# A change to a kernel

A Trainium2 kernel in raw Bass. Each change is traced through the code before it is run; then its result is given, and at the end why.

## The inputs

From the reference program:

~~~python
D_MODEL = 1024
BATCH = 1
SEQ = 256
DEPTH = 1
CHUNK = 64
N_MEM = 256
NORM_EPS = 1e-6
SSD_WIDTH = D_MODEL
SSD_HEAD_DIM = 64
SSD_HEADS = SSD_WIDTH // SSD_HEAD_DIM
SSD_GROUPS = 4
SSD_STATE = 128
SSD_CONV = 4
SSD_CONV_DIM = SSD_WIDTH + 2 * SSD_GROUPS * SSD_STATE
LRU_WIDTH = D_MODEL
LRU_BLOCKS = 16
LRU_BLOCK_W = LRU_WIDTH // LRU_BLOCKS
LRU_CONV = 4
RG_C = 8.0
MIX_WIDTH = SSD_WIDTH + LRU_WIDTH
IN_PROJ = SSD_WIDTH + SSD_CONV_DIM + SSD_HEADS + 2 * LRU_WIDTH
X_HEADS = 4
X_HEAD_DIM = D_MODEL // X_HEADS
N_EXPERTS = 32
TOP_K = 4
D_FF = D_MODEL
SWIGLU_LIMIT = 7.0
SWIGLU_ALPHA = 1.702
MOE_BLOCK = 128
kernel_name = 'hybrid_ssd_rglru_memxattn_moe'
~~~

The reference program's inputs, by name, type and shape:

~~~text
x: float32 [1, 256, 1024]
mem: float32 [1, 256, 1024]
norm_mix: float32 [1, 1024]
w_in: float32 [1, 1024, 5136]
ssd_conv_w: float32 [1, 4, 2048]
ssd_conv_b: float32 [1, 2048]
ssd_dt_bias: float32 [1, 16]
ssd_a_log: float32 [1, 16]
ssd_d: float32 [1, 16]
ssd_norm: float32 [1, 1024]
lru_conv_w: float32 [1, 4, 1024]
lru_conv_b: float32 [1, 1024]
lru_wa: float32 [1, 16, 64, 64]
lru_ba: float32 [1, 1024]
lru_wx: float32 [1, 16, 64, 64]
lru_bx: float32 [1, 1024]
lru_lambda: float32 [1, 1024]
w_out: float32 [1, 2048, 1024]
norm_xattn: float32 [1, 1024]
norm_mem: float32 [1, 1024]
w_q: float32 [1, 1024, 1024]
w_kv: float32 [1, 1024, 2048]
w_o: float32 [1, 1024, 1024]
norm_moe: float32 [1, 1024]
w_router: float32 [1, 1024, 32]
b_router: float32 [1, 32]
w_gate_up: float32 [1, 32, 1024, 2048]
b_gate_up: float32 [1, 32, 2048]
w_down: float32 [1, 32, 1024, 1024]
b_down: float32 [1, 32, 1024]
norm_final: float32 [1024]
~~~

## The kernel

This version passes the check below. Parts that the changes do not touch are left out, as marked.

~~~python
from contextlib import ExitStack
import concourse.bass as bass
from concourse import mybir
F32 = mybir.dt.float32
F32R = mybir.dt.float32r
I32 = mybir.dt.int32
ALU = mybir.AluOpType
ACT = mybir.ActivationFunctionType
AX_X = mybir.AxisListType.X
P = 128
BANK = 512
D = 1024
S = 256
T = S // P
KT = D // P
EPS = 1e-6
HEADS = 16
# ... lines 18 to 22 left out
EXPERTS = 32
TOP_K = 4
SLOTS = 64
PAIRS = EXPERTS // 2
SPILLS = 16
# ... lines 28 to 30 left out
RING = 12
CHUNK_COLS = SLOT // KT
DENSE_RING = 3
WIDE = 4
UNITS = 3
# ... lines 36 to 47 left out
MISC_USES = ([("params", "dve")]
# ... lines 49 to 61 left out
MISC_AT = {name: n for n, (name, _) in enumerate(MISC_USES)}
def frees(who, name):
    return sum(e == who for _, e in MISC_USES[:MISC_AT[name] + 1])
def hybrid_trunk_kernel(nc, x, mem, norm_mix, w_in, ssd_conv_w, ssd_conv_b, ssd_dt_bias, ssd_a_log, ssd_d,
# ... lines 66 to 68 left out
    with ExitStack() as ctx:
        def sb(name, shape, dt=F32):
            return ctx.enter_context(nc.sbuf_tensor(name, shape, dt))
        def sem(name):
            return ctx.enter_context(nc.semaphore(name))
        with ExitStack() as early:
# ... lines 75 to 79 left out
            aT_hi, aT_lo = split("aT_hi", [P, KT, S]), split("aT_lo", [P, KT, S])
# ... lines 81 to 83 left out
        xbc = sb("xbc", [P, 16, S])
# ... lines 85 to 87 left out
        gain_row = sb("gain_row", [P, D])
# ... lines 89 to 91 left out
        before = sb("before", [P, P])
# ... lines 93 to 99 left out
        w_dt = sb("w_dt", [P, KT, HEADS])
        w_dt_hi, w_dt_lo = sb("w_dt_hi", [P, KT, HEADS], F32R), sb("w_dt_lo", [P, KT, HEADS], F32R)
        heads_bc = sb("heads_bc", [P, 3, HEADS])
        dtT = sb("dtT", [HEADS, S])
        d_col = sb("d_col", [P, KT])
        sp = sb("sp", [P, 8, 40])
        dt = sb("dt", [P, T, HEADS])
        dtA = sb("dtA", [P, T, HEADS])
        expA = sb("expA", [P, HEADS])
        lru_rate = sb("lru_rate", [P, KT])
        seg_bias = sb("seg_bias", [P, 3, HEADS])
# ... lines 111 to 113 left out
        lg = sb("lg", [P, T, EXPERTS])
        top8 = sb("top8", [P, T, 8])
        top_neg = sb("top_neg", [P, T])
        rest = sb("rest", [P, T, EXPERTS])
        sel = sb("sel", [P, T, EXPERTS])
        gsum = sb("gsum", [P, 2, T])
        rank_tab = sb("rank_tab", [P, T, EXPERTS + SPILLS + 2])
        gate_tab = sb("gate_tab", [P, T, EXPERTS + SPILLS + 2])
        spill_cols = sb("spill_cols", [EXPERTS, 8])
        one_hot = sb("one_hot", [EXPERTS, 2, SPILLS])
        rgT = sb("rgT", [EXPERTS, 2, S])
        spill_int = sb("spill_int", [1, SPILLS + 1], I32)
        tri = mask3[:, 0:P]
        ones = mask3[:, P:2 * P]
        def slot_view(n):
            return ring[:, n, :].rearrange("p (k s) -> p k s", k=KT)
        gg = slot_view(10)
        rb, ib = kT[:, :, :], v[:, :, :].rearrange("p t (k s) -> p (t k) s", s=S)
        xr, ab = xbc[:, 0:8, :], xbc[:, 8:16, :]
# ... lines 133 to 136 left out
        xsT, bcT = xbc[:, 0:8, :], xbc[:, 8:16, :]
        group_scale = xbc[:, 8:12, :]
        qT = xbc[:, 0:8, :]
        wr = junk[:, 0:KT * EXPERTS].rearrange("p (k e) -> p k e", k=KT)
        br = junk[:, KT * EXPERTS:(KT + 1) * EXPERTS]
        bd = scratch[:, 0:2048].rearrange("p (w j c) -> p w j c", w=2, j=KT)
# ... lines 143 to 149 left out
        put = scratch[:, 512:768]
        xsel = scratch[:, 768:1792].rearrange("p (k c) -> p k c", k=KT)
        g_sb, sig, u_sb = (scratch[:, 1792 + 512 * n:2304 + 512 * n] for n in range(3))
        act_sb = scratch[:, 3328:4352].rearrange("p (b c) -> p b c", b=2)
        actT = scratch[:, 4352:5376].rearrange("p (b j c) -> p b j c", b=2, j=4)
        y_sb = scratch[:, 5376:6400]
# ... lines 156 to 162 stand in the diff
        def misc_bank(name):
            return misc[:, MISC_AT[name] % 4, :]
# ... lines 165 to 172 stand in the diff
        half_used = sem("half_used")
        hi_made, lo_made = sem("hi_made"), sem("lo_made")
        norm_hi, dt_hi, dt_lo = sem("norm_hi"), sem("dt_hi"), sem("dt_lo")
        lru_hi, lru_split, ssd_hi, ssd_split, o_hi = (
            sem(n) for n in ("lru_hi", "lru_split", "ssd_hi", "ssd_split", "o_hi"))
        misc_filled = sem("misc_filled")
        misc_freed = {"dve": sem("misc_freed_dve"), "act": sem("misc_freed_act")}
        squared = {"dve": sem("squared_dve"), "act": sem("squared_act")}
        mean_made, root_made, rstd_made = sem("mean_made"), sem("root_made"), sem("rstd_made")
        normed = {"dve": sem("normed_dve"), "act": sem("normed_act")}
        dve_step = sem("dve_step")
        sp_step, sp_act = sem("sp_step"), sem("sp_act")
        dtA_made, seg_made, rate_made = sem("dtA_made"), sem("seg_made"), sem("rate_made")
        padded, pad_filled, tap_done, convolved = sem("padded"), sem("pad_filled"), sem("tap_done"), sem("convolved")
        wide_freed = sem("wide_freed")
        silu_made = sem("silu_made")
        decay_made, lru_poly, lru_root, lru_out = (sem(n) for n in ("decay_made", "lru_poly", "lru_root", "lru_out"))
        seg_exp, mt_made, power_made, ssd_root, ssd_out = (
            sem(n) for n in ("seg_exp", "mt_made", "power_made", "ssd_root", "ssd_out"))
        ssd_squares = sem("ssd_squares")
        h_added = sem("h_added")
        score_max, prob_exp, prob_made = sem("score_max"), sem("prob_exp"), sem("prob_made")
        logits_made, gate_exp, sel_made, spill_made, spill_filled, hot_made, tables_made = (
            sem(n) for n in ("logits_made", "gate_exp", "sel_made", "spill_made", "spill_filled", "hot_made",
                             "tables_made"))
        pick_made, pick_gate_made, picked, xsel_made = (
            sem(n) for n in ("pick_made", "pick_gate_made", "picked", "xsel_made"))
        g_made, sig_made, gu_freed, act_made = (sem(n) for n in ("g_made", "sig_made", "gu_freed", "act_made"))
        put_turned, put_made, act_turned, actT_made = (
            sem(n) for n in ("put_turned", "put_made", "act_turned", "actT_made"))
        y_made = {"dve": sem("y_made_dve"), "act": sem("y_made_act")}
        gated = sem("gated")
        combined = sem("combined")
        out_made, stored = sem("out_made"), sem("stored")
        def wait_misc_filled(eng, name):
            eng.wait_ge(misc_filled, MISC_AT[name] + 1)
        def wait_misc_free(pe, name):
            n = MISC_AT[name] - 4
            if n >= 0:
                name, who = MISC_USES[n]
                pe.wait_ge(misc_freed[who], frees(who, name))
        def slot_of(n):
            return n % RING
        def first(p):
            return isinstance(p, int) and p == 0
        def is_extra(p, n):
            return first(p) and RING <= n < RING + len(extra)
        def weights(p, n):
            return extra[n - RING] if is_extra(p, n) else ring[:, slot_of(n), :]
        def pair_landed(pe, p, n):
            if is_extra(p, n):
                pe.wait_ge(extra_landed[n - RING], 16)
                return
            slot = slot_of(n)
            fills = len(range(slot, DENSE, DENSE_RING)) if slot < DENSE_RING else 0
            if slot < len(extra) and not first(p):
                fills -= 1
            pe.wait_ge(ring_landed[slot], p * 32 + 16 * (fills + 1 + n // RING))
# ... lines 231 to 238 left out
        def _(sp_):
            def fill(slot, src):
                sp_.dma_start(slot_view(slot), src).then_inc(ring_landed[slot], 16)
            def rows(dst, at, src):
                sp_.dma_start(dst[at:at + src.shape[0], :], src).then_inc(params_landed, 16)
# ... lines 244 to 247 left out
            for at, w in ((BX, lru_bx), (LAM, lru_lambda), (SNORM, ssd_norm), (NMIX, norm_mix), (NX, norm_xattn),
                          (NMEM, norm_mem), (NMOE, norm_moe)):
                rows(rowsB, at - P, w[0].rearrange("(j p) -> j p", p=P))
            XR = 3 * D + HEADS
            def staged(c):
                sp_.wait_ge(lo_made, 2 * c + (2 - 2 * DENSE_RING))
# ... lines 254 to 260 stand in the diff
                for n in range(DENSE_RING):
                    staged(g * DENSE_RING + (8 + n))
                    fill((8 + n) % DENSE_RING, w_in_v[:, :, bass.ds(g * (DENSE_RING * CHUNK_COLS) + n * CHUNK_COLS,
                                                                    CHUNK_COLS)])
            rest_of_dense = ([w_kv_v[:, :, n * CHUNK_COLS:(n + 1) * CHUNK_COLS] for n in range(KV_CHUNKS)]
# ... lines 266 to 269 left out
            for c, src in enumerate(rest_of_dense, KV0):
                staged(c)
                fill(c % DENSE_RING, src)
            def expert_chunk(experts, n, dst, landed):
                if n < 2 * UP_CHUNKS:
                    e, c = experts[n // UP_CHUNKS], n % UP_CHUNKS
                    src = up_v[bass.ds(e, 1), c].rearrange("e p n -> p (e n)")
                else:
                    e, c = experts[n % 2], (n - 2 * UP_CHUNKS) // 2
                    dst = dst.rearrange("p (k n) -> p k n", k=2)
                    src = down_v[bass.ds(e, 1), c].rearrange("e p k n -> p (e k) n")
# ... lines 281 to 297 stand in the diff
                ring_chunk((0, 1), (DENSE + n) % DENSE_RING)
# ... lines 299 to 306 stand in the diff
            for n in range(RING + len(extra), PAIR_CHUNKS):
                used(sp_, 0, n - RING)
                ring_chunk((0, 1), n)
            def refill(p, experts, start=0):
# ... lines 311 to 319 stand in the diff
            sp_.wait_ge(tables_made, 1)
            spills = sp_.value_load(spill_int[0:1, SPILLS:SPILLS + 1], min_val=0, max_val=SPILLS // 2)
            with sp_.If(spills > 0):
                with sp_.Fori(0, spills) as j:
                    refill(j + PAIRS, [sp_.value_load(spill_int[0:1, bass.ds(j * 2 + b, 1)], min_val=0,
                                                      max_val=EXPERTS - 1) for b in range(2)])
            out_v = out[0].rearrange("(t p) d -> p t d", p=P)
            for t in range(T):
                for half in range(2):
                    at = slice(half * BANK, (half + 1) * BANK)
                    sp_.wait_ge(out_made, 2 * t + half + 1)
                    sp_.dma_start(out_v[:, t, at], xn[:, t, at]).then_inc(stored, 16)
            sp_.wait_ge(stored, 16 * 2 * T)
        @block.gpsimd
        def _(pool):
# ... lines 335 to 349 left out
                      allow_small_or_imprecise_dtypes=True).then_inc(consts_made, 1)
            pool.iota(spill_id[:, :], pattern=[[1, SPILLS]], base=0, channel_multiplier=0,
                      allow_small_or_imprecise_dtypes=True).then_inc(consts_made, 1)
            pool.iota(spill_base[:, :], pattern=[[SLOTS, SPILLS]], base=SLOTS, channel_multiplier=0,
                      allow_small_or_imprecise_dtypes=True).then_inc(consts_made, 1)
# ... lines 355 to 366 stand in the diff
                pool.tensor_tensor(w_lo[:, n % UNITS, :, :], slot_view(slot)[:, KH * half:KH * (half + 1), :],
                                   w_hi[:, n % UNITS, :, :], ALU.subtract).then_inc(lo_made, 1)
            ROUND = 2 * DENSE_RING
            with pool.Fori(0, 2 * DENSE // ROUND) as g:
                for n in range(ROUND):
                    make_lo(g * ROUND, n)
            for n in range(2 * DENSE % ROUND):
                make_lo(2 * DENSE // ROUND * ROUND, n)
# ... lines 375 to 380 stand in the diff
                return mem_sb, junk.rearrange("p (t d) -> p t d", t=T), mem_sb
            return h, xn, xn
        NORM_GAIN = {0: NMIX, 1: NMEM, 2: NX, 3: NMOE}
        def split_T(n):
            return (mT_hi, mT_lo) if n == 1 else (aT_hi, aT_lo)
        @block.scalar
        def _(act):
            h_v = x[0].rearrange("(t p) d -> p t d", p=P)
            act.dma_start(h[:, :, :], h_v).then_inc(x_landed, 16)
            act.dma_start(w_dt[:, :, :], w_in_v[:, :, 3 * D:3 * D + HEADS]).then_inc(heads_landed, 16)
            for n, w in enumerate((ssd_dt_bias, ssd_a_log, ssd_d)):
                act.dma_start(heads_bc[:, n, :], w[0:1, :].broadcast_to([P, HEADS])).then_inc(heads_landed, 16)
# ... lines 393 to 396 left out
            def norm_squares(n):
                src, sq, dst = norm_stage(n)
                for half in range(2):
                    if n >= 2:
                        act.wait_ge(h_added, 4 * (n - 2) + 2 * half + 1)
                    at = slice(half * BANK, (half + 1) * BANK)
# ... lines 403 to 415 left out
            def norm_turned(n):
                for b in range(4):
                    wait_misc_filled(act, f"norm{n}_{b}")
                    bank = misc_bank(f"norm{n}_{b}")
# ... lines 420 to 425 left out
            def make_hi(end):
                for u in range(units[0], end):
                    c, half = u // 2, u % 2
                    old = u - UNITS
                    if old >= 0:
                        act.wait_ge(half_used if old % 2 == 0 else chunk_used, old // 2 + 1)
                    act.wait_ge(ring_landed[c % DENSE_RING], 16 * (c // DENSE_RING + 1))
                    act.activation(w_hi[:, u % UNITS, :, :],
                                   slot_view(c % DENSE_RING)[:, KH * half:KH * (half + 1), :], ACT.Copy)\
                        .then_inc(hi_made, 1)
                units[0] = max(units[0], end)
            def bank_of(c):
                return wide[:, c % WIDE, :].rearrange("p (j s) -> p j s", j=2)
            def leave(c, dst, func, done):
                make_hi(2 * c + 5)
                act.wait_ge(chunk_used, c + 1)
                act.activation(dst, bank_of(c), func).then_inc(done, 1)
                if c not in (7, 19):
                    make_hi(2 * c + 6)
            act.wait_ge(consts_made, 5)
            act.wait_ge(x_landed, 16)
# ... lines 447 to 452 stand in the diff
            act.wait_ge(sp_step, 1)
            act.activation(sp[:, 2, :], sp[:, 1, :], ACT.Exp).then_inc(sp_act, 1)
            act.activation(expA[:, :], heads_bc[:, 1, :], ACT.Exp).then_inc(sp_act, 1)
            act.wait_ge(sp_step, 2)
            act.activation(sp[:, 4, :], sp[:, 3, :], ACT.Ln).then_inc(sp_act, 1)
            make_hi(UNITS + 1)
            def pad_copy(c, n):
                if n >= 2:
                    act.wait_ge(convolved, n - 1)
                leave(c, xpad[:, n % 2, :, 3:3 + S], ACT.Copy, pad_filled)
            act.wait_ge(padded, 1)
            for c in range(4):
                pad_copy(c, c)
            act.wait_ge(mem_landed, 16)
            norm_squares(1)
            for c in range(4, 8):
                if c == 5:
                    norm_scale(1)
                j = 2 * (c - 4)
                leave(c, gg[:, j:j + 2, :], ACT.Gelu_apprx_tanh, wide_freed)
            norm_turned(1)
            for j in range(KT):
                wait_misc_filled(act, f"lru{j}")
                bank = misc_bank(f"lru{j}")
                act.activation(rb[:, j, :], bank[:, 0:S], ACT.Sigmoid, bias=par[:, BA + j:BA + j + 1])
                act.activation(ib[:, j, :], bank[:, S:2 * S], ACT.Sigmoid, bias=par[:, BX + j:BX + j + 1])\
                    .then_inc(misc_freed["act"], 1)
            act.wait_ge(rate_made, 1)
            act.wait_ge(misc_freed["act"], frees("act", "lru7"))
            for j in range(KT):
                if j in (0, 3, 6):
                    make_hi(2 * 8 + 4 + j // 3)
                act.activation(ab[:, j, :], rb[:, j, :], ACT.Exp, scale=lru_rate[:, j:j + 1])
# ... lines 486 to 488 left out
            make_hi(2 * 9 + 6)
# ... lines 490 to 494 left out
            def silu(n):
                act.wait_ge(convolved, 4 + n + 1)
                act.activation(xbc[:, 2 * n:2 * n + 2, :], xbc[:, 2 * n:2 * n + 2, :], ACT.Silu).then_inc(silu_made, 1)
# ... lines 498 to 502 left out
            make_hi(2 * 20 + 5)
            act.wait_ge(seg_made, 1 + 1)
            act.activation(mt[:, 0, :, :], mt[:, 0, :, :], ACT.Exp).then_inc(seg_exp, 1)
            for q in range(KV_CHUNKS):
                if q == 0:
                    act.wait_ge(lru_out, 1)
                    act.activation(aT_hi[:, :, :], gg, ACT.Copy).then_inc(lru_hi, 1)
                dst = kT[:, 2 * q:2 * q + 2, :] if q < 4 else v[:, :, (q - 4) * CHUNK_COLS:(q - 3) * CHUNK_COLS]
                leave(KV0 + q, dst, ACT.Copy, wide_freed)
                if q + 1 < 8:
                    act.wait_ge(seg_made, q + 3)
                    act.activation(mt[:, (q + 1) % 2, :, :], mt[:, (q + 1) % 2, :, :], ACT.Exp).then_inc(seg_exp, 1)
# ... lines 515 to 517 left out
            for half in range(2):
                make_hi(2 * OUT0 + 6 + 2 * half)
                at = slice(KH * half, KH * (half + 1))
                act.wait_ge(ssd_out, half + 1)
                act.activation(mT_hi[:, at, :], zs[:, at, :], ACT.Copy).then_inc(ssd_hi, 1)
            make_hi(2 * Q0 + 2)
# ... lines 524 to 531 left out
            def prob_exps(hd):
# ... lines 533 to 538 left out
                last.then_inc(misc_freed["act"], 1)
# ... lines 540 to 544 left out
            def copy_out(name, dst):
                wait_misc_filled(act, name)
                act.activation(dst, misc_bank(name).rearrange("p (j s) -> p j s", j=2), ACT.Copy)\
                    .then_inc(misc_freed["act"], 1)
# ... lines 549 to 570 left out
            for b in (1, 3):
# ... lines 572 to 577 left out
                last.then_inc(misc_freed["act"], 1)
            for t in range(T):
                act.wait_ge(logits_made, t + 1)
                act.activation(rest[:, t, :], lg[:, t, :], ACT.Exp, bias=top_neg[:, t:t + 1]).then_inc(gate_exp, 1)
            preload(ACT.Sigmoid)
            def experts(p):
# ... lines 584 to 600 left out
            act.wait_ge(tables_made, 1)
            spills = act.value_load(spill_int[0:1, SPILLS:SPILLS + 1], min_val=0, max_val=SPILLS // 2)
# ... lines 603 to 606 left out
            for t in range(T):
                act.wait_ge(combined, spills + (PAIRS - 1 + t + 1))
# ... lines 609 to 613 left out
        def _(pe):
            def norm_turn(n):
# ... lines 616 to 618 left out
                for b in range(4):
                    name = f"norm{n}_{b}"
                    wait_misc_free(pe, name)
                    for j in range(2):
                        k = 2 * b + j
                        for t in range(T):
                            last = pe.transpose(misc_bank(name)[:, j * S + t * P:j * S + (t + 1) * P],
                                                dst[:, t, k * P:(k + 1) * P], ident[:, :])
                    last.then_inc(misc_filled, 1)
            def split_product(c, half, src, product, needs):
                u = 2 * c + half
                if needs:
                    pe.wait_ge(misc_freed["dve"], frees("dve", needs[half]))
                hi, lo = w_hi[:, u % UNITS, :, :], w_lo[:, u % UNITS, :, :]
# ... lines 633 to 640 left out
            def project_T(c, src, needs=None):
                def product(k, w, acts, first, last_pass):
                    for j in range(2):
                        last = pe.matmul(wide[:, c % WIDE, j * S:(j + 1) * S], w[:, j * P:(j + 1) * P], acts[:, k, :],
                                         start=(first and k == 0 and j == 0), stop=(last_pass and k == KT - 1),
                                         skip_group_check=True)
                    return last
                for half in range(2):
                    split_product(c, half, src, product, needs)
            def project_v(c, src):
                def product(k, w, acts, first, last_pass):
                    for t in range(T):
                        last = pe.matmul(wide[:, c % WIDE, t * S:(t + 1) * S], acts[:, k, t * P:(t + 1) * P], w,
                                         start=(first and k == 0 and t == 0), stop=(last_pass and k == KT - 1),
# ... lines 655 to 658 left out
            def project_rows(c, src, n, first_half, last_half, needs=None):
                def product(k, w, acts, first, last_pass):
                    at = n % 2 * CHUNK_COLS
                    for t in range(T):
                        last = pe.matmul(wide[:, 2 * t + n // 2, at:at + CHUNK_COLS], acts[:, k, t * P:(t + 1) * P], w,
                                         start=(first_half and n % 2 == 0 and first and k == 0),
                                         stop=(last_half and last_pass and k == KT - 1), skip_group_check=True)
                    return last
                for half in range(2):
                    split_product(c, half, src, product, needs)
            x_T, mem_T = (aT_hi, aT_lo), (mT_hi, mT_lo)
            lru_T, ssd_T, o_T = (aT_hi, aT_lo), (mT_hi, mT_lo), (mT_hi, mT_lo)
            pe.wait_ge(consts_made, CONSTS)
            pe.wait_ge(params_landed, 16 * 12)
            bank = misc_bank("params")
# ... lines 674 to 692 stand in the diff
                        last = pe.transpose(misc_bank("dt")[:, t * HEADS:(t + 1) * HEADS], dtT[:, t * P:(t + 1) * P],
                                            ident[0:HEADS, 0:HEADS])
                    last.then_inc(misc_filled, 1)
            for s in range(WIDE):
                pe.wait_ge(pad_filled, s + 1)
                in_chunk(1, s)
            wait_misc_free(pe, "cumsum")
            pe.wait_ge(dtA_made, 1)
            bank = misc_bank("cumsum")
            for t in range(T):
                pe.matmul(bank[:, t * HEADS:(t + 1) * HEADS], tri, dtA[:, t, :], start=True, stop=True)
            pe.matmul(bank[:, 2 * HEADS:3 * HEADS], ones, dtA[:, 0, :], start=True, stop=True).then_inc(misc_filled, 1)
# ... lines 705 to 707 left out
            for j in range(KT):
                wait_misc_free(pe, f"lru{j}")
                bank = misc_bank(f"lru{j}")
                for w in range(2):
                    last = pe.matmul(bank[:, w * S:(w + 1) * S], bd[:, w, j, :], xr[:, j, :], start=True, stop=True)
                last.then_inc(misc_filled, 1)
            for s in range(WIDE):
                pe.wait_ge(wide_freed, s + 1)
                in_chunk(2, s)
            for s in range(WIDE):
                pe.wait_ge(wide_freed, 4 + s + 1)
                in_chunk(3, s)
            for s in range(WIDE):
# ... lines 721 to 723 left out
            pe.wait_ge(misc_freed["dve"], frees("dve", "norm1_3"))
            project_T(KV0, mem_T)
            pe.wait_ge(silu_made, 4)
            for t in range(T):
                for half in range(2):
                    name = f"xdt{2 * t + half}"
                    wait_misc_free(pe, name)
                    for j in range(4):
                        last = pe.transpose(misc_bank(name)[:, j * P:(j + 1) * P],
                                            xsT[:, 4 * half + j, t * P:(t + 1) * P], ident[:, :])
                    last.then_inc(misc_filled, 1)
            def decay_rows(q):
                name = f"rows{q}"
                wait_misc_free(pe, name)
                for hh in range(2):
                    for t in range(T):
                        at = hh * S + t * P
                        last = pe.matmul(misc_bank(name)[:, at:at + P],
                                         dtA[:, t, 2 * q + hh:2 * q + hh + 1].broadcast_to([P, P]), tri,
                                         start=True, stop=True)
                last.then_inc(misc_filled, 1)
            def ssd_heads(q):
# ... lines 746 to 755 left out
                last.then_inc(misc_filled, 1)
            decay_rows(0)
            pe.wait_ge(silu_made, 8)
            for g in range(GROUPS):
# ... lines 760 to 762 left out
                pe.matmul(bank[:, S:S + P], bcT[:, g, P:S], bcT[:, GROUPS + g, P:S], start=True, stop=True)\
                    .then_inc(misc_filled, 1)
# ... lines 765 to 775 left out
            for n in range(2):
# ... lines 777 to 783 left out
                last.then_inc(misc_filled, 1)
# ... lines 785 to 792 left out
            def q_chunk(c):
                project_T(Q0 + c, x_T, ("norm2_1", "norm2_3") if c == 0 else None)
            def score(hd):
# ... lines 796 to 798 left out
                for t in range(T):
                    for k in range(2):
                        last = pe.matmul(misc_bank(name)[:, t * S:(t + 1) * S], qT[:, 2 * hd + k, t * P:(t + 1) * P],
                                         kT[:, 2 * hd + k, :], start=(k == 0), stop=(k == 1))
                last.then_inc(misc_filled, 1)
            def prob_turn(hd):
# ... lines 805 to 807 left out
                for m in range(T):
                    for t in range(T):
                        at = m * S + t * P
                        last = pe.transpose(misc_bank(name)[:, at:at + P], prob[:, hd, t, m * P:(m + 1) * P], ident[:, :])
                last.then_inc(misc_filled, 1)
            def attend(hd):
                name = f"o{hd}"
                wait_misc_free(pe, name)
                pe.wait_ge(misc_freed["act"], frees("act", f"probT{hd}"))
                for d in range(2):
                    for m in range(T):
                        at = (2 * hd + d) * P
                        last = pe.matmul(misc_bank(name)[:, d * S:(d + 1) * S], v[:, m, at:at + P], probT[:, hd, m, :],
                                         start=(m == 0), stop=(m == 1))
                last.then_inc(misc_filled, 1)
# ... lines 823 to 839 left out
            for n in range(4):
                project_rows(O0 + n, o_T, n, True, True, ("o1", "o3") if n == 0 else None)
            def start_sum(half):
                pe.wait_ge(h_added, 4 * T - 2 + 2 * half)
                for t in range(T):
# ... lines 845 to 854 stand in the diff
                    last = pe.matmul(misc_bank("logits")[:, t * EXPERTS:(t + 1) * EXPERTS], xT[:, k, t * P:(t + 1) * P],
                                     wr[:, k, :], start=(k == 0), stop=(k == KT - 1))
            last.then_inc(misc_filled, 1)
            wait_misc_free(pe, "rank")
            pe.wait_ge(sel_made, T)
            bank = misc_bank("rank")
            pe.matmul(bank[:, 0:EXPERTS], before[:, :], sel[:, 0, :], start=True, stop=True)
            pe.matmul(bank[:, EXPERTS:2 * EXPERTS], ones, sel[:, 0, :], start=True, stop=False)
            pe.matmul(bank[:, EXPERTS:2 * EXPERTS], before[:, :], sel[:, 1, :], start=False, stop=True)
            for t in range(T):
# ... lines 865 to 871 stand in the diff
                    for t in range(T):
                        last = pe.matmul(pair_ps[1][:, k * P:(k + 1) * P], xn[:, t, k * P:(k + 1) * P],
                                         pick[:, t, :], start=(t == 0), stop=(t == T - 1))
                last.then_inc(picked, 1)
            def combine(t):
# ... lines 877 to 881 left out
            def up_bias(p, b):
                ps = pair_ps[b]
                pe.wait_ge(bias_landed[b], p * 32 + 32)
                for n in range(2):
                    for half in range(2):
                        at = half * D + n * BANK
                        pe.matmul(ps[SLOTS * half:SLOTS * (half + 1), n * BANK:(n + 1) * BANK],
                                  ones[32 * b:32 * b + 1, 0:SLOTS], bias_up[32 * b:32 * b + 1, at:at + BANK],
                                  start=True, stop=False, skip_group_check=True)
            def gate_up(p, b):
                ps = pair_ps[b]
                for k in range(UP_CHUNKS):
                    chunk = UP_CHUNKS * b + k
                    pair_landed(pe, p, chunk)
                    for n in range(2):
                        for half in range(2):
                            at = half * D + n * BANK
# ... lines 899 to 914 left out
            def experts(p):
# ... lines 916 to 941 left out
                last.then_inc(bias_used, 1)
# ... lines 943 to 976 left out
            pe.wait_ge(tables_made, 1)
            with pe.Fori(1, PAIRS) as p:
                experts(p)
            spills = pe.value_load(spill_int[0:1, SPILLS:SPILLS + 1], min_val=0, max_val=SPILLS // 2)
# ... lines 981 to 983 left out
            pe.wait_ge(y_made["act"], spills + PAIRS)
            pe.wait_ge(y_made["dve"], spills + PAIRS)
            pe.wait_ge(put_made, spills + PAIRS)
# ... lines 987 to 989 left out
        def _(dve):
# ... lines 991 to 1015 left out
            def norm_turned(n):
                hi, lo = split_T(n)
                for b in range(4):
# ... lines 1019 to 1025 left out
                    last.then_inc(misc_freed["dve"], 1)
            def freed(ins):
                ins.then_inc(misc_freed["dve"], 1)
# ... lines 1029 to 1032 left out
            dve.wait_ge(misc_freed["dve"], 1)
            norm_turned(0)
            dve.wait_ge(dt_hi, 1)
            dve.tensor_tensor(w_dt_lo[:, :, :], w_dt[:, :, :], w_dt_hi[:, :, :], ALU.subtract).then_inc(dt_lo, 1)
            wait_misc_filled(dve, "dtT")
            freed(dve.tensor_copy(dtT[:, :], misc_bank("dtT")[0:HEADS, 0:S]))
# ... lines 1039 to 1045 left out
            dve.wait_ge(misc_freed["dve"], frees("dve", "dt"))
            dve.scalar_tensor_tensor(out=sp[:, 1, :], in0=sp[:, 0, :], scalar=-1.0, in1=sp[:, 0, :], op0=ALU.mult,
                                     op1=ALU.min).then_inc(sp_step, 1)
            dve.wait_ge(sp_act, 1)
            dve.tensor_scalar(sp[:, 3, :], sp[:, 2, :], 1.0, None, ALU.add).then_inc(sp_step, 1)
            dve.wait_ge(sp_step, 2)
# ... lines 1052 to 1055 left out
            dve.wait_ge(sp_act, 3)
# ... lines 1057 to 1061 left out
            dve.tensor_scalar(lru_rate[:, :], sp[:, 5, 32:40], -RG_C, None, ALU.mult).then_inc(rate_made, 1)
# ... lines 1063 to 1093 left out
            dve.tensor_copy(seg_bias[:, 1, :], bank[:, 2 * HEADS:3 * HEADS]).then_inc(dve_step, 1)
            steps[0] += 1
            dve.tensor_scalar(seg_bias[:, 0, :], bank[:, 0:HEADS], -1.0, None, ALU.mult)
            dve.tensor_scalar(seg_bias[:, 2, :], bank[:, HEADS:2 * HEADS], -1.0, None, ALU.mult).then_inc(misc_freed["dve"], 1)
            dve.wait_ge(misc_freed["dve"], frees("dve", "cumsum"))
# ... lines 1099 to 1103 left out
            dve.wait_ge(misc_filled, MISC_AT["norm0_3"] + 1)
# ... lines 1105 to 1124 left out
            def exponents(q):
# ... lines 1126 to 1139 left out
                last.then_inc(misc_freed["dve"], 1)
            def exponents_done(q):
                dve.wait_ge(misc_freed["dve"], frees("dve", f"rows{q}"))
                dve.tensor_copy(sp[:, 0, q:q + 1], seg_bias[:, 0, 0:1]).then_inc(seg_made, 1)
# ... lines 1144 to 1149 left out
            dve.wait_ge(misc_freed["dve"], frees("dve", "cb3"))
            for q in range(8):
                if q == 1:
                    dve.wait_ge(lru_hi, 1)
                    dve.tensor_tensor(aT_lo[:, :, :], gg, aT_hi[:, :, :], ALU.subtract).then_inc(lru_split, 1)
# ... lines 1155 to 1166 left out
                dve.wait_ge(misc_freed["dve"], frees("dve", name))
                step(dve.tensor_tensor(zs[:, q, :], zs[:, q, :], xs, ALU.mult))
                dve.tensor_tensor(xs, zs[:, q, :], zs[:, q, :], ALU.mult).then_inc(ssd_squares, 1)
            for n in range(2):
                name = f"power{n}"
                wait_misc_filled(dve, name)
                last = dve.tensor_scalar(group_scale[:, 2 * n:2 * n + 2, :],
                                         misc_bank(name).rearrange("p (g s) -> p g s", g=2), 1.0 / 256, EPS,
                                         ALU.mult, ALU.add)
                freed(last)
            dve.wait_ge(misc_freed["dve"], frees("dve", "power1"))
            dve.tensor_copy(sp[:, 0, 0:1], seg_bias[:, 0, 0:1]).then_inc(power_made, 1)
# ... lines 1179 to 1186 left out
            for half in range(2):
                at = slice(KH * half, KH * (half + 1))
                dve.wait_ge(ssd_hi, half + 1)
                dve.tensor_tensor(mT_lo[:, at, :], zs[:, at, :], mT_hi[:, at, :], ALU.subtract).then_inc(ssd_split, 1)
            def add_to_h(n, last_chunk):
                for half in range(2):
                    dve.wait_ge(chunk_used, last_chunk - 2 + 2 * half)
                    at = slice(half * BANK, (half + 1) * BANK)
# ... lines 1195 to 1203 left out
            def attended(hd):
                dve.wait_ge(o_hi, hd + 1)
                at = slice(2 * hd, 2 * hd + 2)
                freed(dve.tensor_tensor(mT_lo[:, at, :], misc_bank(f"o{hd}").rearrange("p (j s) -> p j s", j=2),
                                        mT_hi[:, at, :], ALU.subtract))
            for hd in range(X_HEADS):
# ... lines 1210 to 1213 left out
                step(dve.tensor_reduce(soft[:, hd, 0, :], misc_bank(name).rearrange("p (t m) -> p t m", t=T), AX_X, ALU.max))
                dve.tensor_scalar(soft[:, hd, 1, :], soft[:, hd, 0, :], -X_SCALE, None, ALU.mult).then_inc(score_max, 1)
                dve.wait_ge(misc_freed["act"], frees("act", name))
# ... lines 1217 to 1223 left out
            norm(3)
            for b in (0, 2):
                wait_misc_filled(dve, f"norm3_{b}")
                bank = misc_bank(f"norm3_{b}")
                for j in range(2):
                    k = 2 * b + j
# ... lines 1230 to 1236 stand in the diff
            freed(last)
            dve.wait_ge(misc_freed["dve"], frees("dve", "logits"))
            for t in range(T):
                step(dve.max(top8[:, t, :], lg[:, t, :]))
            for t in range(T):
                dve.tensor_scalar(top_neg[:, t:t + 1], top8[:, t, 0:1], -1.0, None, ALU.mult).then_inc(logits_made, 1)
# ... lines 1243 to 1255 left out
            bank = misc_bank("rank")
            for t in range(T):
                step(dve.scalar_tensor_tensor(out=rank_tab[:, t, 0:EXPERTS], in0=sel[:, t, :], scalar=-4096.0,
                                              in1=bank[:, t * EXPERTS:(t + 1) * EXPERTS], op0=ALU.mult, op1=ALU.add))
            step(dve.tensor_scalar(rank_tab[:, :, 0:EXPERTS], rank_tab[:, :, 0:EXPERTS], 4096.0, None, ALU.add))
            freed(dve.tensor_copy(spill_cols[:, 0:1], bank[0:EXPERTS, 2 * EXPERTS:2 * EXPERTS + 1]))
            dve.wait_ge(misc_freed["dve"], frees("dve", "rank"))
            for t in range(T):
                last = dve.tensor_scalar(gate_tab[:, t, 0:EXPERTS], rest[:, t, :], gsum[:, 1, t:t + 1], None, ALU.mult)
            step(last)
            def make_pick(p):
                for t in range(T):
                    for b in range(2):
                        at = slice(SLOTS * b, SLOTS * (b + 1))
                        last = dve.tensor_scalar(pick[:, t, at], slot_id[:, at], rank_tab[:, t, bass.ds(p * 2 + b, 1)],
                                                 None, ALU.is_equal)
                last.then_inc(pick_made, 1)
            def make_pick_gate(p):
                for t in range(T):
                    for b in range(2):
                        at = slice(SLOTS * b, SLOTS * (b + 1))
                        last = dve.tensor_scalar(pick_gate[:, t, at], slot_id[:, at],
                                                 rank_tab[:, t, bass.ds(p * 2 + b, 1)],
                                                 gate_tab[:, t, bass.ds(p * 2 + b, 1)], ALU.is_equal, ALU.mult)
                last.then_inc(pick_gate_made, 1)
            def take_xsel(p):
                dve.wait_ge(picked, p + 1)
                dve.tensor_tensor(xsel, pair_ps[1].rearrange("p (k c) -> p k c", k=KT),
                                  par[:, NMOE:NMOE + KT].unsqueeze(2).broadcast_to([P, KT, P]), ALU.mult)\
# ... lines 1285 to 1297 left out
            def experts(p):
# ... lines 1299 to 1313 left out
            experts(0)
# ... lines 1315 to 1317 left out
            step(dve.tensor_copy(spill_cols[:, 5:6], sums[0:EXPERTS, 0:1]))
            dve.tensor_scalar(spill_int[:, SPILLS:SPILLS + 1], sums[0:1, 1:2], 0.5, 0.25, ALU.mult, ALU.add)
            step(dve.tensor_tensor(spill_cols[:, 6:7], spill_cols[:, 5:6], spill_cols[:, 4:5], ALU.add))
            step(dve.tensor_scalar(spill_cols[:, 7:8], spill_cols[:, 5:6], float(SLOTS), None, ALU.mult))
            step(dve.tensor_scalar(one_hot[:, 0, :], spill_id[0:EXPERTS, :], spill_cols[:, 5:6], None, ALU.is_ge))
            dve.scalar_tensor_tensor(out=one_hot[:, 1, :], in0=spill_id[0:EXPERTS, :], scalar=spill_cols[:, 6:7],
                                     in1=one_hot[:, 0, :], op0=ALU.is_lt, op1=ALU.mult)
            dve.tensor_scalar(rgT[:, 0, :], turned[0:EXPERTS, 0:S], spill_cols[:, 7:8], None, ALU.add)
            dve.tensor_copy(rgT[:, 1, :], turned[0:EXPERTS, S:2 * S]).then_inc(hot_made, 1)
            n0, n1 = EXPERTS, EXPERTS + SPILLS
# ... lines 1328 to 1330 left out
            for t in range(T):
                dve.tensor_tensor(rank_tab[:, t, n0:n1], sums[:, t * SPILLS:(t + 1) * SPILLS], spill_base[:, :],
                                  ALU.subtract)
                dve.tensor_copy(gate_tab[:, t, n0:n1], sums[:, (2 + t) * SPILLS:(3 + t) * SPILLS])
            dve.tensor_copy(spill_int[:, 0:SPILLS], sums[0:1, 4 * SPILLS:5 * SPILLS]).then_inc(tables_made, 1)
            dve.wait_ge(tables_made, 1)
            with dve.Fori(1, PAIRS) as p:
                experts(p)
            spills = dve.value_load(spill_int[0:1, SPILLS:SPILLS + 1], min_val=0, max_val=SPILLS // 2)
# ... lines 1340 to 1346 stand in the diff
                    .then_inc(mean_made, 1)
                dve.wait_ge(root_made, 4 + t + 1)
                dve.reciprocal(stats[:, 4, 5, t:t + 1], stats[:, 4, 4, t:t + 1]).then_inc(rstd_made, 1)
                dve.wait_ge(rstd_made, 4 + t + 1)
                for half in range(2):
                    at = slice(half * BANK, (half + 1) * BANK)
                    dve.scalar_tensor_tensor(out=xn[:, t, at], in0=wide[:, 2 * t + half, :],
                                             scalar=stats[:, 4, 5, t:t + 1], in1=gain_row[:, at], op0=ALU.mult,
                                             op1=ALU.mult).then_inc(out_made, 1)
_INS = ['x', 'mem', 'norm_mix', 'w_in', 'ssd_conv_w', 'ssd_conv_b', 'ssd_dt_bias', 'ssd_a_log', 'ssd_d', 'ssd_norm',
        'lru_conv_w', 'lru_conv_b', 'lru_wa', 'lru_ba', 'lru_wx', 'lru_bx', 'lru_lambda', 'w_out',
        'norm_xattn', 'norm_mem', 'w_q', 'w_kv', 'w_o', 'norm_moe', 'w_router', 'b_router',
        'w_gate_up', 'b_gate_up', 'w_down', 'b_down', 'norm_final']
_OUTS = [((1, 256, 1024), 'float32')]
def kernel(**inputs):
# ... lines 1362 to 1371 left out
    for i, (shape, dtype) in enumerate(_OUTS):
# ... lines 1373 to 1378 left out
~~~

## The check

Each version is built for the chip and then run in the instruction-level simulator with its race detector on. The run must end, and the outputs must be finite and agree with the reference within bounds. A version can fail by a data race, a semaphore race, a deadlock, NaN or inf, wrong values, a read of memory that it has not written, or a refusal by the build. The simulator fills memory that was never written with NaN and refuses most reads of bytes that still belong to an earlier tile.

## Change 1, to the kernel above

~~~diff
--- before.py
+++ after.py
@@ -156,7 +156,7 @@
         bias_up = kT[:, :, :].rearrange("p k s -> p (k s)")
         bias_down = junk[:, D:2 * D]
         extra = [v[:, :, :].rearrange("p t d -> p (t d)"), xbc[:, 0:8, :].rearrange("p k s -> p (k s)"),
-                 xbc[:, 8:16, :].rearrange("p k s -> p (k s)")]
+                 xbc[:, 8:16, :].rearrange("p k s -> p (k s)"), h[:, :, :].rearrange("p t d -> p (t d)")]
         wide = ctx.enter_context(nc.psum_tensor("wide", [P, 4, BANK], F32))
         misc = ctx.enter_context(nc.psum_tensor("misc", [P, 4, BANK], F32))
         pair_ps = [misc[:, 2 * n:2 * n + 2, :].rearrange("p b n -> p (b n)") for n in range(2)]
@@ -165,8 +165,8 @@
         consts_made = sem("consts_made")
         x_landed, mem_landed = sem("x_landed"), sem("mem_landed")
         params_landed, heads_landed, gates_landed = sem("params_landed"), sem("heads_landed"), sem("gates_landed")
-        router_landed = sem("router_landed")
-        extra_landed = [sem(f"extra_landed{n}") for n in range(3)]
+        router_landed, gain_landed = sem("router_landed"), sem("gain_landed")
+        extra_landed = [sem(f"extra_landed{n}") for n in range(4)]
         ring_landed = [sem(f"ring_landed{n}") for n in range(RING)]
         bias_landed, bias_used = [sem(f"bias_landed{n}") for n in range(2)], sem("bias_used")
         chunk_used = sem("chunk_used")
@@ -254,7 +254,7 @@
             for c in range(8):
                 if c >= DENSE_RING:
                     staged(c)
-                if c == DENSE_RING:
+                if c == 5:
                     sp_.dma_start(mem_sb, mem[0].rearrange("(t p) d -> p t d", p=P)).then_inc(mem_landed, 16)
                 fill(c % DENSE_RING, w_in_v[:, :, XR + c * CHUNK_COLS:XR + (c + 1) * CHUNK_COLS])
             with sp_.Fori(0, 4) as g:
@@ -281,17 +281,12 @@
                 sp_.dma_start(dst, src).then_inc(landed, 16)
             def ring_chunk(experts, n):
                 expert_chunk(experts, n, ring[:, slot_of(n), :], ring_landed[slot_of(n)])
-            def bias_chunk(experts):
-                for b, e in enumerate(experts):
-                    row = slice(32 * b, 32 * b + 1)
-                    sp_.dma_start(bias_up[row, :], b_gate_up[0, bass.ds(e, 1), :]).then_inc(bias_landed[b], 16)
-                    sp_.dma_start(bias_down[row, :], b_down[0, bass.ds(e, 1), :]).then_inc(bias_landed[b], 16)
             sp_.wait_ge(lru_split, 1)
             sp_.wait_ge(chunk_used, O0)
             for n in (10, 11, 8, 9):
                 ring_chunk((0, 1), n)
             sp_.wait_ge(chunk_used, O0 + 1)
-            for n in range(len(extra)):
+            for n in range(3):
                 expert_chunk((0, 1), RING + n, extra[n], extra_landed[n])
             for n in range(DENSE_RING):
                 staged(DENSE + n)
@@ -299,8 +294,8 @@
             sp_.wait_ge(chunk_used, DENSE)
             for n in range(DENSE_RING, 8):
                 ring_chunk((0, 1), n)
-            sp_.wait_ge(misc_filled, MISC_AT["logits"] + 1)
-            bias_chunk((0, 1))
+            sp_.wait_ge(misc_filled, MISC_AT["norm3_0"] + 1)
+            expert_chunk((0, 1), RING + 3, extra[3], extra_landed[3])
             for n in range(len(extra)):
                 used(sp_, 0, n)
                 ring_chunk((2, 3), n)
@@ -311,9 +306,6 @@
                 for n in range(start, PAIR_CHUNKS):
                     used(sp_, p - 1, n + RING) if n < RING else used(sp_, p, n - RING)
                     ring_chunk(experts, n)
-                    if n == start:
-                        sp_.wait_ge(bias_used, p)
-                        bias_chunk(experts)
             refill(1, (2, 3), len(extra))
             with sp_.Fori(2, PAIRS) as p:
                 refill(p, (p * 2, p * 2 + 1))
@@ -355,12 +347,11 @@
             pool.iota(part_id[:, :], pattern=[[0, 1]], base=0, channel_multiplier=1,
                       allow_small_or_imprecise_dtypes=True).then_inc(consts_made, 1)
             pool.memset(xpad[:, :, :, 0:3], 0.0).then_inc(padded, 1)
+            pool.wait_ge(ring_landed[0], 16)
             for w, src in enumerate((lru_wa, lru_wx)):
                 blocks = src[0].rearrange("(j b) i o -> b i j o", b=2)
                 for b in range(2):
                     pool.dma_start(bd[64 * b:64 * b + 64, w, :, 64 * b:64 * b + 64], blocks[b]).then_inc(gates_landed, 16)
-            pool.dma_start(gain_row[:, :], norm_final.rearrange("(a d) -> a d", a=1).broadcast_to([P, D]))\
-                .then_inc(router_landed, 16)
             def make_lo(u, n):
                 pool.wait_ge(hi_made, u + (n + 1))
                 slot, half = n // 2, n % 2
@@ -375,6 +366,25 @@
             pool.wait_ge(ssd_split, 2)
             pool.dma_start(wr, w_router[0].rearrange("(k p) e -> p k e", p=P)).then_inc(router_landed, 16)
             pool.dma_start(br, b_router[0:1, :].broadcast_to([P, EXPERTS])).then_inc(router_landed, 16)
+            pool.dma_start(gain_row[:, :], norm_final.rearrange("(a d) -> a d", a=1).broadcast_to([P, D]))\
+                .then_inc(gain_landed, 16)
+            def load_biases(experts):
+                for b, e in enumerate(experts):
+                    row = slice(32 * b, 32 * b + 1)
+                    pool.dma_start(bias_up[row, :], b_gate_up[0, bass.ds(e, 1), :]).then_inc(bias_landed[b], 16)
+                    pool.dma_start(bias_down[row, :], b_down[0, bass.ds(e, 1), :]).then_inc(bias_landed[b], 16)
+            pool.wait_ge(misc_filled, MISC_AT["logits"] + 1)
+            load_biases((0, 1))
+            with pool.Fori(1, PAIRS) as p:
+                pool.wait_ge(bias_used, p)
+                load_biases((p * 2, p * 2 + 1))
+            pool.wait_ge(tables_made, 1)
+            spills = pool.value_load(spill_int[0:1, SPILLS:SPILLS + 1], min_val=0, max_val=SPILLS // 2)
+            with pool.If(spills > 0):
+                with pool.Fori(0, spills) as j:
+                    pool.wait_ge(bias_used, j + PAIRS)
+                    load_biases([pool.value_load(spill_int[0:1, bass.ds(j * 2 + b, 1)], min_val=0,
+                                                 max_val=EXPERTS - 1) for b in range(2)])
         CONSTS = 13
         def norm_stage(n):
             if n == 1:
@@ -447,6 +457,7 @@
             norm(0)
             act.wait_ge(misc_freed["dve"], 1)
             norm_turned(0)
+            make_hi(2)
             act.wait_ge(heads_landed, 64)
             act.activation(w_dt_hi[:, :, :], w_dt[:, :, :], ACT.Copy).then_inc(dt_hi, 1)
             make_hi(UNITS)
@@ -674,19 +685,19 @@
             pe.transpose(bank[:, 0:P], rowsA[:, :], ident[:, :])
             pe.transpose(bank[:, P:PAR], rowsB[:, :], ident[0:PAR - P, 0:PAR - P]).then_inc(misc_filled, 1)
             norm_turn(0)
-            wait_misc_free(pe, "dtT")
-            pe.wait_ge(misc_freed["dve"], frees("dve", "norm0_3"))
-            pe.wait_ge(dt_lo, 1)
-            for k in range(KT):
-                for n, (a, w) in enumerate(((aT_hi, w_dt_hi), (aT_lo, w_dt_hi), (aT_hi, w_dt_lo))):
-                    last = pe.matmul(misc_bank("dtT")[0:HEADS, 0:S], w[:, k, :], a[:, k, :],
-                                     start=(k == 0 and n == 0), stop=(k == KT - 1 and n == 2))
-            last.then_inc(misc_filled, 1)
             def in_chunk(g, s):
-                project_T(g * WIDE + s, x_T)
+                project_T(g * WIDE + s, x_T, ("norm0_1", "norm0_3") if g == 0 and s == 0 else None)
             for s in range(WIDE):
                 in_chunk(0, s)
                 if s == 0:
+                    wait_misc_free(pe, "dtT")
+                    pe.wait_ge(dt_lo, 1)
+                    for k in range(KT):
+                        for n, (a, w) in enumerate(((aT_hi, w_dt_hi), (aT_lo, w_dt_hi), (aT_hi, w_dt_lo))):
+                            last = pe.matmul(misc_bank("dtT")[0:HEADS, 0:S], w[:, k, :], a[:, k, :],
+                                             start=(k == 0 and n == 0), stop=(k == KT - 1 and n == 2))
+                    last.then_inc(misc_filled, 1)
+                if s == 1:
                     wait_misc_free(pe, "dt")
                     pe.wait_ge(misc_freed["dve"], frees("dve", "dtT"))
                     for t in range(T):
@@ -845,10 +856,11 @@
                     pe.matmul(wide[:, 2 * t + half, :], ident[:, :], h[:, t, half * BANK:(half + 1) * BANK], start=True,
                               stop=False, skip_group_check=True)
             start_sum(0)
+            start_sum(1)
             norm_turn(3)
             pe.wait_ge(misc_freed["dve"], frees("dve", "norm3_3"))
             pe.wait_ge(misc_freed["act"], frees("act", "norm3_3"))
-            pe.wait_ge(router_landed, 48)
+            pe.wait_ge(router_landed, 32)
             wait_misc_free(pe, "logits")
             for t in range(T):
                 for k in range(KT):
@@ -865,7 +877,6 @@
                 last = pe.matmul(bank[0:EXPERTS, 2 * EXPERTS:2 * EXPERTS + 1], sel[:, t, :], ones[:, 0:1],
                                  start=(t == 0), stop=(t == 1))
             last.then_inc(misc_filled, 1)
-            start_sum(1)
             def gather(p):
                 pe.wait_ge(pick_made, p + 1)
                 for k in range(KT):
@@ -1230,7 +1241,7 @@
                     last = dve.tensor_scalar(xT[:, k, :], bank[:, j * S:(j + 1) * S], par[:, NMOE + k:NMOE + k + 1],
                                              None, ALU.mult)
                 last.then_inc(misc_freed["dve"], 1)
-            dve.wait_ge(router_landed, 48)
+            dve.wait_ge(router_landed, 32)
             wait_misc_filled(dve, "logits")
             for t in range(T):
                 last = dve.tensor_tensor(lg[:, t, :], misc_bank("logits")[:, t * EXPERTS:(t + 1) * EXPERTS], br, ALU.add)
@@ -1340,7 +1351,7 @@
             with dve.If(spills > 0):
                 with dve.Fori(0, spills) as j:
                     experts(j + PAIRS)
-            dve.wait_ge(router_landed, 48)
+            dve.wait_ge(gain_landed, 16)
             for t in range(T):
                 dve.wait_ge(squared["act"], 8 + t + 1)
                 dve.tensor_scalar(stats[:, 4, 3, t:t + 1], stats[:, 4, 0, t:t + 1], 1.0 / D, EPS, ALU.mult, ALU.add)\
~~~

### Trace

1. The diff, in order.
- `extra` gains a fourth buffer, `h` viewed as [128, 2048].
- New semaphore `gain_landed`; `extra_landed` grows to four.
- SP issues the `mem_sb` DMA at c == 5 instead of 3.
- SP loses `bias_chunk`; the early extras stay at three; extra 3 is filled after `norm3_0`; the bias part of `refill` goes.
- Pool waits `ring_landed[0]` before the `bd` DMAs; the `gain_row` DMA moves to the end; Pool gains `load_biases`, a Fori, a value_load and an If.
- ACT gains `make_hi(2)` before `w_dt_hi`.
- PE runs the `dtT` matmuls after input chunk 0 and the `dt` transposes after chunk 1; chunk 0 gets `needs`.
- `start_sum(1)` moves before `norm_turn(3)`.
- The `router_landed` waits become 32, and the final DVE wait is `gain_landed` 16.

2. Is ring counting right with four extras? Each pair fills every slot twice (`p * 32`), so a pair has 24 chunks. Pair 0 puts chunks 12..15 in extras, so slots 0..3 get one pair-0 expert fill each. For slot 3, DENSE_RING = 3 gives `fills` = 0, and `fills -= 1` gives -1. Pair 1, chunk 3 waits 32 + 16*(-1+1+0) = 32, the count after pair 0's chunk 3 and pair 1's chunk 3. Chunk 15 of pair 1 waits 48, its third fill. At p = 15, chunk 3 waits 480: 16 + 14*32 + 16 = 480. SP loads pair-1 chunks 0..3 after `used(sp_, 0, n)`, then pair-0 chunks 16..23, then `refill(1, (2, 3), 4)`. Counts agree.

3. Is `h` free when extra 3 lands? Its PE readers are the `start_sum` matmuls, now both ahead of `norm_turn(3)`. The Trainium skill's TensorE page says that matmuls complete in program order, so the `norm3_0` increment follows those reads. ACT and DVE read `h` to make `xn`, and the transposes read `xn`; the waits of `norm_turn` are in left-out lines, but the printed loop has no per-half wait, and its first bank already reads both `t`. `start_sum(1)` waits `h_added` 4*2-2+2 = 8, the full count of two additions, so banks 1 and 3 of `wide` have been read by then. The `h` reuse holds as far as printed.

4. Does the later `mem_sb` load block anything? At c = 5 it follows `staged(5)`, `lo_made` ≥ 6. ACT waits `mem_landed` only after `pad_copy` 0..3, and that stretch calls `make_hi(11)`, which needs chunk 5's fill, issued after the same `staged(5)`. Nothing new is awaited by ACT there.

5. Pool's wait `ring_landed[0]` ≥ 16: could another fill meet it? The second fill of slot 0 is chunk 3, behind `staged(3)`, `lo_made` ≥ 2, and Pool makes lo only after this wait. Only the first fill can meet it, and SP issues that one without a staged wait.

6. Biases on Pool. The load for (0, 1) waits for `logits`, as SP did. Fori p = 1 waits `bias_used` 1 and loads (2, 3); p = 15 waits 15 and loads (30, 31). The PE wait `bias_landed[b]` ≥ p*32+32 matches two DMAs of 16 per row per pair. The spill loop waits j+16 after `tables_made`. `spill_int` is written by DVE before `tables_made`. Rows, experts and counts match the removed code.

7. Router and gain. `wr` and `br` give 2*16 = 32, the new bound. `gain_row` has its own 16, awaited before its only printed reader. Closed.

8. PE chunk 0 with `needs`: half 0 waits for `norm0_1` and half 1 for `norm0_3`. Half 0 reads k = 0..3, which are banks b = 0, 1. It fits. The misc order stays params, norm0_0..3, dtT, dt, so the fill counts are unchanged.

9. Now the new position of `dtT` and `dt`. PE order: in_chunk(0,0), dtT, in_chunk(0,1), dt, in_chunk(0,2). Chunk c uses units 2c and 2c+1 of `w_hi`: chunk 0 uses 0 and 1; chunk 1 uses 2 and 3. Which units has ACT made by then?
ACT order: `norm_turned(0)`, `make_hi(2)` (units 0, 1), `w_dt_hi`, `make_hi(UNITS)` with UNITS = 3 (unit 2), then `act.wait_ge(sp_step, 1)`, two Exps, `act.wait_ge(sp_step, 2)`, Ln, and only then `make_hi(UNITS + 1)`, which makes unit 3.

10. Who raises `sp_step`? On DVE the first increment is on the write of `sp[:, 1, :]`, after `dve.wait_ge(misc_freed["dve"], frees("dve", "dt"))`. The second is on `sp[:, 3, :]`, after `sp_act` 1. ACT reads `sp[:, 1, :]` right after its wait for 1, and DVE waits `sp_step` 2 right after the second increment, so these are increments 1 and 2. Freeing `dt` requires DVE to have consumed the bank that PE fills with the `dt` transposes. Lines 1039 to 1045, which read it, are left out, but its data exists only after PE's `dt` step.

11. Does chunk 0 run, so that PE truly gets this far? Units 0 and 1 are made by `make_hi(2)`; Pool needs only `hi_made` for its lo. `dt_lo` needs `dt_hi`, which ACT gives before any `sp_step` wait. `dtT` completes, and DVE copies it. Chunk 1 half 0 uses unit 2, made. Chunk 1 half 1 uses unit 3, in `w_hi[:, 0]`, and its lo from Pool: `make_lo` waits `hi_made` ≥ 4. ACT is at `hi_made` = 3, held by `sp_step` ≥ 1.

12. Could unit 3 be made elsewhere? Every `make_hi` printed before that point ends at 3, and DVE and Pool do not write `w_hi`. Could PE pass without it? The waits of `split_product` sit in left-out lines, but the product reads `w_hi[:, u % UNITS]` and `w_lo`, and Pool's lo for unit 3 is itself blocked. So the cycle is: PE (chunk 1, half 1) waits for unit 3; ACT waits for `sp_step` 1; DVE waits for `dt`; PE issues `dt` only after chunk 1. Before the change `dt` came after chunk 0, which needs units 0 and 1 only, so `make_hi(3)` sufficed.

13. Weighing. The ring, `h`, bias, gain and `start_sum` changes close as far as printed. The cycle in steps 9 to 12 depends on no timing and is met in the first input chunks, before any extra or bias is loaded. The forecast is a deadlock: PE stands at chunk 1's second half, ACT at `sp_step` 1 and DVE at `dt`.

Verdict before the run: it deadlocks (chance of passing: 3 in 100).

### Result

The version deadlocked.

~~~text
DeadlockException: Deadlock detected!
simulate(): machine quiescent with 54 timeline(s) still parked — deadlock:
  core 0 I-1690: parked on SemWait { wait: SyncWait { sync_type: semaphore, id: 129, ant_name: Some("hi_made"), wait_mode: sem_ge_imm, wait_value: Some(4), wait_reg: None }, receive_overhead_ns: 29 }
  core 0 I-1708: parked on DeviceAc
~~~

## Trying a fix

Steps 9 to 12 found it. The parked wait `hi_made` ≥ 4 is likely Pool's `make_lo` for unit 3; the message is cut after instruction I-1708. The repair makes unit 3 before ACT waits for `sp_step`, and keeps the new place of `dt`.

~~~diff
--- before.py
+++ after.py
@@ -461,5 +461,5 @@
             act.wait_ge(heads_landed, 64)
             act.activation(w_dt_hi[:, :, :], w_dt[:, :, :], ACT.Copy).then_inc(dt_hi, 1)
-            make_hi(UNITS)
+            make_hi(UNITS + 1)
             act.wait_ge(sp_step, 1)
             act.activation(sp[:, 2, :], sp[:, 1, :], ACT.Exp).then_inc(sp_act, 1)
~~~

Unit 3 reuses slot 0, so ACT now waits for `half_used` 1 and chunk 1's fill. Neither needs `sp_step`: `dt_hi` is already given and chunk 0 has both units. PE can finish chunk 1 and issue `dt`. The later `make_hi(UNITS + 1)` becomes empty; unit 4 waits for `chunk_used` 1 as before. The main risk is a second fault in the change's later parts, such as the `h` reuse or Pool's bias loads, which the deadlock hid. Chance of passing: 85 in 100.

The patched version passed the check.

The run confirms that making unit 3 earlier breaks the cycle; the patched version was not run on a chip. It cures the fault and gives up nothing: `sp_step` cannot rise before PE has unit 3. The later `make_hi(UNITS + 1)` is empty and can go. "likely Pool's `make_lo`" is doubtful: the message has an immediate, `wait_reg: None`, while Pool's count includes the loop value `g * ROUND`. PE's left-out wait fits better. The printed part of the message names no wait on `sp_step` or for `dt`; those are read from the code. The repair also rests on PE's increment of `half_used`, which stands in left-out lines; the pass bears it out.

## Why change 1 failed

The rule comes from the code: each engine's stream is in order, so a wait holds back everything behind it, and a cycle of such waits cannot be met by any increment. In the passing kernel the `dt` transposes stood under `if s == 0:`, after chunk 0, whose units ACT had made before it stopped. A chip would hang too (not run); the Trainium skill's page on debugging hangs lists unsatisfiable semaphore waits as a cause.

The trace in hindsight. The forecast was right, with the real cause; steps 9 to 12 decided it.

Step 12 has one false phrase: "Every `make_hi` printed before that point ends at 3". `make_hi(2)` ends at 2, and only `make_hi(UNITS)` ends at 3; the conclusion stands. The ring counts (32, 48, 480), the `staged` bounds 2 and 6, and `h_added` 8 recount correctly.

Steps 10 and 12 lean on left-out lines: the DVE reads of `dt` and the waits in `split_product`. Step 3 leans on the left-out waits of `norm_turn`. The deadlock, and the pass once unit 3 came earlier, bear out the first two. The failing run did not test what steps 2 to 7 say about later parts of the program. The patched version keeps those changes and passed, but no run tested one of them alone.

To carry over. When work is moved later in an engine's stream, past other work, list what that other work needs and check that no engine making it first waits, directly or through other engines, for a result of the moved work.
